# A change to a kernel

A Trainium2 kernel in raw Bass. Each change is traced through the code before it is run; then its result is given, and at the end why.

## The inputs

From the reference program:

~~~python
D_MODEL = 1024
BATCH = 1
SEQ = 256
DEPTH = 2
DEC_BATCH = 8
DEC_SEQ = 1
PAST_LEN = 2048
PAGE_SIZE = 128
N_AB_LAYERS = (DEPTH + 1) // 2
N_C_LAYERS = DEPTH // 2
CHUNK = 64
GLA_HEADS = 4
GLA_DK = D_MODEL // 2 // GLA_HEADS
GLA_DV = D_MODEL // GLA_HEADS
GLA_KEY = GLA_HEADS * GLA_DK
GLA_VAL = GLA_HEADS * GLA_DV
GLA_RANK = 16
GLA_NORMALIZER = 16.0
SSD_INNER = D_MODEL
SSD_HEADDIM = 64
SSD_HEADS = SSD_INNER // SSD_HEADDIM
SSD_STATE = 128
SSD_GROUPS = 2
SSD_CONV = 4
SSD_CONV_DIM = SSD_INNER + 2 * SSD_GROUPS * SSD_STATE
HG_EXPAND = 128
HG_HEADS = D_MODEL // HG_EXPAND
HG_F = HG_HEADS * HG_EXPAND
HG_I = D_MODEL
HG_DI = HG_I // HG_HEADS
N_EXPERTS = 16
N_GROUPS = 4
EXPERTS_PER_GROUP = N_EXPERTS // N_GROUPS
TOP_K = 2
D_FF_EXPERT = 512
ALPHA = (2 * DEPTH) ** 0.25
BETA = (8 * DEPTH) ** -0.25
EPS = 1e-5
AB_SPLITS = (GLA_KEY, GLA_KEY, GLA_VAL, GLA_VAL, GLA_RANK, SSD_INNER, SSD_CONV_DIM, SSD_HEADS)
AB_IN = sum(AB_SPLITS)
C_IN = sum(C_SPLITS)
~~~

The reference program's inputs, by name, type and shape:

~~~text
x_prompt: float32 [1, 256, 1024]
x_sample: float32 [8, 1, 1024]
state_gla: float32 [1, 8, 4, 128, 256]
state_ssd: float32 [1, 8, 16, 128, 64]
state_conv: float32 [1, 8, 3, 1536]
state_hgrn: float32 [1, 8, 8, 128, 128]
w_in_ab: float32 [1, 1024, 5664]
w_gk2: float32 [1, 16, 512]
b_gk2: float32 [1, 512]
gla_norm_w: float32 [1, 256]
conv_w: float32 [1, 4, 1536]
conv_b: float32 [1, 1536]
dt_bias: float32 [1, 16]
a_log: float32 [1, 16]
d_skip: float32 [1, 16]
ssd_norm_w: float32 [1, 1024]
w_out_ab: float32 [1, 2048, 1024]
w_in_c: float32 [1, 1024, 4096]
lower_bounds: float32 [2, 1024]
hg_norm_w: float32 [1, 128]
w_out_c: float32 [1, 1024, 1024]
router_w: float32 [1024, 16]
router_bias: float32 [16]
w_gate: float32 [2, 16, 1024, 512]
w_up: float32 [2, 16, 1024, 512]
w_down: float32 [2, 16, 512, 1024]
ln1_w: float32 [2, 1024]
ln1_b: float32 [2, 1024]
ln2_w: float32 [2, 1024]
ln2_b: float32 [2, 1024]
~~~

## The kernel

This version passes the check below. Parts that the changes do not touch are left out, as marked.

~~~python
import itertools
from contextlib import ExitStack
import concourse.bass as bass
from concourse import mybir
F32 = mybir.dt.float32
ALU = mybir.AluOpType
ACT = mybir.ActivationFunctionType
AX = mybir.AxisListType.X
P = 128
D = 1024
DC = D // P
NP = 256
NB = 8
T = NP + NB
# ... lines 15 to 39 left out
C_POINTS = [12] + [(DC * 12 + sum(C_FEED) * h + at) // DC
                   for h in range(8) for at in (sum(C_FEED[:4]), sum(C_FEED[:7]), sum(C_FEED))]
# ... lines 42 to 55 left out
AB_POINTS = [AB_GLA] + [(DC * AB_GLA + HEAD_POINTS[2] * h + at) // DC for h in range(4) for at in HEAD_POINTS]
# ... lines 57 to 63 left out
def ab_col(c):
    if c < Z0:
        return 128 * c
    return (3088 + 128 * (c - Z0)) if c < XS0 else 4112 + 128 * (c - XS0)
def trunk_program(nc, ins, outs):
# ... lines 69 to 74 stand in the diff
        sems = {}
        def sem(name):
            if name not in sems:
                sems[name] = ctx.enter_context(nc.semaphore(name))
            return sems[name]
        bank = [ctx.enter_context(nc.psum_tensor(f"bank{i}", [P, 512], F32)) for i in range(8)]
        ring = sb("ring", [P, SLOTS, SLOT_W])
        xT = sb("xT", [P, DC, T])
        A = sb("A", [P, AB_CHUNKS, T])
        W = sb("W", [P, 10880])
        ident = sb("ident", [P, P])
        ones = sb("ones", [P, P])
        mean_ones = sb("mean_ones", [P, P])
        causal = sb("causal", [P, P])
        restart = sb("restart", [P, NP])
        vecs = sb("vecs", [P, VEC_N])
# ... lines 91 to 94 left out
        small = sb("small", [16, 4])
        lbc = sb("lbc", [P, 3, 8])
        score = sb("score", [P, 3, E_N])
        gate = sb("gate", [P, 3, E_N])
        rt = sb("rt", [P, 8, 3, E_N])
        later = sb("later", [P, 16])
        itself = sb("itself", [P, 16])
        wins = sb("wins", [P, 8])
        quarter = sb("quarter", [P, E_N])
        strict = sb("strict", [P, P])
# ... lines 105 to 110 stand in the diff
                n *= s
            assert base + n <= W.shape[1]
            v = W[:, base:base + n]
            if len(shape) == 2:
                v = v.rearrange("p (a b) -> p a b", a=shape[0])
# ... lines 116 to 120 left out
        def place_of(n):
            return EXTRA if PLACE[n] == SLOTS else ring[:, PLACE[n], :]
        def chunks(n, k):
            return place_of(n).rearrange("p (c n) -> p c n", c=k)
        HALF = NB // 2
        def states(n, heads):
            return ring[:, PLACE[n], :].rearrange("p (b h v) -> p b h v", b=HALF, h=heads)
        AB_IN0, GLA_ST0, SSD_ST0, AB_OUT0, MOE0 = 0, 11, 13, 15, 19
# ... lines 129 to 144 left out
        HG_ST0 = C_IN0 + 4
        C_IN4 = HG_ST0 + 2
# ... lines 147 to 202 left out
        def gathered(eng, copy, i, g):
            eng.wait_ge(sem("gather_ready"), 4 * g + (i + 1))
            copy(xg.rearrange("p e c s -> p c e s")[:, 2 * i:2 * i + 2, :, 0:PCAP],
# ... lines 206 to 210 left out
        MOE_READ = ("moe_gate", "moe_up", "moe_down")
        @block.sync
        def _(sp):
            def last_reader(n):
# ... lines 215 to 223 stand in the diff
                    pair, i = divmod(n - MOE0, 6)
                    return MOE_READ[i // 2], 2 * (pair + 1)
# ... lines 226 to 232 stand in the diff
                    return "out1_ready", 4 * (n - C_OUT0 + 1)
                pair, i = divmod(n - MOE1, 6)
                return MOE_READ[i // 2], 2 * (PAIRS + pair + 1)
            def fill(n, src):
# ... lines 237 to 242 left out
                sp.dma_start(place_of(n), src).then_inc(sem(f"slot_filled{PLACE[n]}"), 16)
            def fill_half(n, half, src):
# ... lines 245 to 247 left out
                elif BEFORE[n] >= 0:
                    name, value = last_reader(BEFORE[n])
                    sp.wait_ge(sem(name), value - 1 + half if name in MOE_READ else value)
                sp.dma_start(place_of(n)[:, HALF_W * half:HALF_W * (half + 1)], src[:, HALF_W * half:HALF_W * (half + 1)]
                             ).then_inc(sem(f"{FILLED[half]}{PLACE[n]}"), 16)
            def fill_experts(n0, layer):
                for pair in range(PAIRS):
                    views = [expert_views(layer, bass.ds(2 * pair + j, 1)) for j in range(2)]
                    for i in range(3):
                        for half in range(2):
                            for j in range(2):
                                fill_half(n0 + 6 * pair + 2 * i + j, half, views[j][i])
            def fill_over(layer):
                sp.wait_ge(sem("over_known"), layer + 1)
                flag = sp.value_load(over[0:1, 0:1], min_val=0, max_val=1)
                with sp.If(flag > 0):
                    for name in MOE_READ:
                        sp.wait_ge(sem(name), 2 * PAIRS * (layer + 1))
                    with sp.Fori(0, E_N) as e:
                        sp.wait_ge(sem("over_read"), E_N * layer + e + 1)
                        for i, src in enumerate(expert_views(layer, bass.ds(e, 1))):
# ... lines 269 to 276 left out
            for g in range(11):
                fill(AB_IN0 + g, w_ab[g])
                if g == 1:
                    for i in range(2):
                        fill(GLA_ST0 + i, st_gla[i])
                if g == 2:
                    for i in range(2):
                        fill(SSD_ST0 + i, st_ssd[i])
# ... lines 285 to 290 left out
            for i in range(2):
                fill(HG_ST0 + i, st_hgrn[i])
# ... lines 293 to 307 left out
        gkg = sb("gkg", [P, 4, T])
        decx = sb("decx", [P, 8, NB])
        glan_half = sb("glan_half", [P, 2])
# ... lines 311 to 330 left out
        def head_area(h):
            b = 3072 * (h % 2)
            names = {}
            for i, n in enumerate(["G", "E1", "E2", "EL", "EG", "QD"]):
# ... lines 335 to 342 left out
        hms = sb("hms", [P, 2, 4])
        QS = area(9232, 2, NB)
        READ = area(9248, 512)
        def decode_state(layer, h, b):
            n0, heads = (HG_ST0, 8) if layer else (GLA_ST0, 4)
            return states(n0 + b // HALF, heads)[:, b % HALF, h, :]
        def ssd_state(g, b):
            return states(SSD_ST0 + b // HALF, 16)[:, b % HALF, 8 * g:8 * g + 8, :]
        def tokens(layer, dv):
            flat = A[:, Z0:Z0 + 2, :].rearrange("p a t -> p (a t)")[:, 0:512] if layer == 0 else HSQ[:, 256:512]
            return flat.rearrange("p (i v) -> p i v", v=dv)
        every32 = ident[:, :].rearrange("p (q r) -> p q r", r=32)[:, :, 0]
        def c_copied(eng, chunk):
# ... lines 356 to 366 stand in the diff
            return bank[4 if layer else 2]
        def read_turned(layer, J):
            return bank[4][:, 256:256 + J * NB] if layer else bank[2][:, 400:400 + J * NB]
        def spread_bank(pr):
            return bank[(5, 1, 2, 1)[pr]]
        def half_ready(eng, n, half):
            eng.wait_ge(sem(f"{FILLED[half]}{PLACE[n]}"), 16 * (NTH[n] if half else NTH_HALF[n]))
# ... lines 374 to 393 left out
        dtT_rows = sb("dtT", [P, 3, T])
        dtT = dtT_rows[0:16]
        @block.gpsimd
        def _(pool):
            st = Steps(pool, "pool_steps")
            st.add(pool.memset(ident[:, :], 0.0))
# ... lines 400 to 413 left out
            st.add(pool.affine_select(out=ident[:, :], in_=ident[:, :], compare_op=ALU.not_equal, fill=1.0, base=0,
# ... lines 415 to 432 left out
            def store_prompt_state(layer, h, dv, dst_p):
                pool.wait_ge(sem("heads_states_ready"), 4 * layer + h + 1)
                pool.dma_start(dst_p[0, 0, h], ST[:, h % 2, NC - 1, 0:dv]).then_inc(
                    sem(f"heads_prompt_state_stored{h % 2}"), 16)
# ... lines 437 to 442 stand in the diff
                for j in range(2):
                    t = gate_tanh(G0 + 2 * h + j)
                    st.add(pool.tensor_scalar(t, t, 1.0, glan_half[:, j:j + 1], ALU.add, ALU.mult))
                st.settle()
# ... lines 447 to 474 left out
            def decay_ssd(h):
                g, half = h // 2, h % 2
                if h == 0:
                    pool.wait_ge(sem("tm_steps"), 2)
                slot_ready(pool, SSD_ST0 + half)
                for b in range(HALF * half, HALF * (half + 1)):
                    s = ssd_state(g, b)
# ... lines 482 to 496 stand in the diff
            st.add(pool.memset(s_xdec[:, :], 0.0))
# ... lines 498 to 504 stand in the diff
                if g == 0:
                    gate_head_gla(2)
                    gate_head_gla(3)
                    pool.wait_ge(sem("conv_done"), len(CONV))
                    pool.dma_start(conv_rows, convout).then_inc(sem("conv_stored"), 16)
# ... lines 510 to 516 stand in the diff
                for e in range(4):
                    st.add(pool.tensor_copy(xg[:, e, :, PCAP:CAP], xT[:, :, NP:T]))
                st.settle()
                pool.sem_inc(sem("decode_inputs"), 1)
            def norm_adds(k, bcol):
                for i, c in enumerate(NORM_ADDS["pool"]):
# ... lines 523 to 526 left out
            stage_end(pool, 2)
            norm_adds(0, V_LN1B)
            stage_end(pool, 3)
            expert_start(0)
            norm_adds(1, V_LN2B)
# ... lines 532 to 554 stand in the diff
            pe.wait_ge(sem("consts_made"), 1)
            def project_small():
                pe.wait_ge(sem("w_small_loaded"), 16)
                for half in range(2):
                    pe.wait_ge(sem(f"x_loaded{half}"), 16)
                    for i in range(2):
                        for c in range(4 * half, 4 * half + 4):
                            mm = pe.matmul(bank[5 + i][0:16, 0:T], wsmall[:, c, 16 * i:16 * i + 16], xT[:, c, :],
                                           start=(c == 0), stop=(c == DC - 1))
                        if half == 1:
# ... lines 565 to 585 left out
                feed(HEAD_FEED[k])
            project_small()
            feed(DC)
            project_gates()
            feed(DC * (AB_AHEAD - 1))
# ... lines 591 to 599 stand in the diff
                    if h >= 1:
# ... lines 601 to 608 stand in the diff
                    pe.wait_ge(sem("heads_prepared"), n + 1)
                    if h >= 1:
                        pe.wait_ge(sem("heads_scores_masked"), n)
                    if h >= 2:
                        pe.wait_ge(sem("heads_reads_placed"), n - 1)
# ... lines 614 to 616 left out
                                       hb["E2"][:, s], hb["E1"][:, s], start=True, stop=True)
                    mm.then_inc(sem("heads_scores_ready"), 1)
                    for i in range(NC // 2):
                        s = slice(i * P, (i + 1) * P)
                        tr = pe.transpose(bank[3][:, s], hb["EL"][:, s], ident[:, :])
# ... lines 622 to 642 stand in the diff
                    pe.wait_ge(sem("heads_states_ready"), n + 1)
                    if h >= 1:
                        pe.wait_ge(sem("heads_out_placed"), n)
                    for i in range(2):
                        o = [bank[5][C * k:C * k + C, i * dv:(i + 1) * dv] for k in range(2)]
                        for k in range(2):
                            c = 2 * i + k
                            mm = pe.matmul(o[k], SC[:, h % 2, c * C:(c + 1) * C], hb["vtm"][:, i, 0:dv],
                                           start=True, stop=(c == 0))
                        for k in range(2):
                            c = 2 * i + k
                            if c > 0:
                                mm = pe.matmul(o[k], hb["QD"][:, c * C:(c + 1) * C], ST[:, h % 2, c - 1, 0:dv],
                                               start=False, stop=True)
                        if i == 1:
                            mm.then_inc(sem("heads_out_ready"), 1)
# ... lines 659 to 667 stand in the diff
                            mm = pe.matmul(bank[3][32 * q:32 * q + 32, i * dv:(i + 1) * dv],
                                           QS[:, h % 2, b:b + 1].to_broadcast([P, 32]), decode_state(layer, h, b),
                                           start=True, stop=True)
                    mm.then_inc(sem("heads_reads_ready"), 1)
                def turn_out(h):
                    n = H0 + h
                    pe.wait_ge(sem("heads_scaled"), n + 1)
                    for i in range(NB // 4):
                        for j in range(J):
                            mm = pe.matmul(read_turned(layer, J)[:, j * NB + 4 * i:j * NB + 4 * i + 4],
                                           READ[:, i * dv + j * P:i * dv + (j + 1) * P], every32, start=True, stop=True)
                    mm.then_inc(sem("heads_reads_turned"), 1)
                    for j in range(J):
                        for i in range(2):
                            tr = pe.transpose(bank[5][:, j * NP + i * P:j * NP + (i + 1) * P],
                                              tokens(layer, dv)[:, i, j * P:(j + 1) * P], ident[:, :])
                    tr.then_inc(sem("heads_out_turned"), 1)
                turn_v(0)
                if layer == 0:
                    feed(4)
                between()
# ... lines 689 to 700 stand in the diff
                    fill(h, 3)
# ... lines 702 to 711 stand in the diff
                    if h + 1 < nh:
                        update(h + 1)
                    fill(h, 10)
                    fill(h, 11)
                tail()
                turn_out(nh - 1)
            def decays_token_major():
                pe.wait_ge(sem("dt_steps"), 2)
                t = bank[6]
                for c in range(NCS):
                    s = slice(c * CS, (c + 1) * CS)
                    pe.transpose(t[:, 16 * c:16 * c + 16], dtT[:, 1, s], ident[0:16, 0:16])
                    pe.transpose(t[:, 32 + 16 * c:48 + 16 * c], dtT[:, 0, s], ident[0:16, 0:16])
                pe.transpose(t[0:NB, 64:80], dtT[:, 0, NP:T], ident[0:16, 0:16])
                for c in range(NCS):
                    pe.matmul(t[:, 80 + 16 * c:96 + 16 * c],
                              dtT[:, 1, (c + 1) * CS - 1:(c + 1) * CS].to_broadcast([16, P]), ident[0:16, 0:16],
                              start=True, stop=True)
                for b in range(NB):
                    mm = pe.matmul(t[:, 112 + 16 * b:128 + 16 * b],
                                   dtT[:, 2, NP + b:NP + b + 1].to_broadcast([16, P]), ident[0:16, 0:16],
# ... lines 733 to 741 left out
            for g in range(2):
# ... lines 743 to 746 left out
                for c in range(NCS):
                    s = slice(c * CS, (c + 1) * CS)
                    pe.transpose(bank[4][:, 256 + c * P:256 + (c + 1) * P], BT[:, s], ident[:, :])
                pe.transpose(bank[7][0:NB, 0:P], BT[:, NP:T], ident[:, :])
                for c in range(NCS):
                    s = slice(c * CS, (c + 1) * CS)
                    for j in range(4):
                        pe.transpose(bank[1 + c][:, j * P:(j + 1) * P], A[:, XS0 + 4 * g + j, s], ident[:, :])
                for j in range(4):
                    pe.transpose(bank[3][0:NB, j * P:(j + 1) * P], A[:, XS0 + 4 * g + j, NP:T], ident[:, :])
# ... lines 757 to 760 left out
                def spread_g(pr):
                    for i in range(2):
                        h = 8 * g + 2 * pr + i
                        mm = pe.matmul(spread_bank(pr)[:, i * NP:(i + 1) * NP],
                                       ident[:, h:h + 1].to_broadcast([P, P]), dtT_rows[:, 1, 0:NP],
# ... lines 766 to 797 left out
                for j in range(4):
                    h = 8 * g + 2 * j
                    for i in range(2):
                        mm = pe.matmul(bank[5][64 * i:64 * i + 64, j * P:(j + 1) * P],
                                       ident[:, h + i:h + i + 1].to_broadcast([P, 64]), dtT_rows[:, 2, CS:NP],
# ... lines 803 to 822 left out
                def reads(i):
                    for q in range(4):
                        b = 4 * i + q
                        mm = pe.matmul(bank[5 + 2 * i][32 * q:32 * q + 32, :], CT[:, NP + b:NP + b + 1].to_broadcast([P, 32]),
# ... lines 827 to 878 left out
            def experts(n0, layer):
# ... lines 880 to 886 left out
                def turn_tokens(i):
                    b, c0 = i // 2, 4 * (i % 2)
                    for c in range(c0, c0 + 4):
                        tr = pe.transpose(bank[4 + i][:, (c % 4) * P:(c % 4 + 1) * P],
                                          xT[:, c, b * P:(b + 1) * P], ident[:, :])
                    tr.then_inc(sem("xtm_turned"), 1)
                turn_tokens(0)
                pe.wait_ge(sem("moe_logits"), 3 * layer + 2)
                for b, n in enumerate((P, P, NB)):
# ... lines 896 to 900 left out
                def keep_clock(count):
                    for i in range(count):
                        pe.matmul(bank[0][:, 0:P], ident[:, :], causal[:, :], start=True, stop=True)
# ... lines 904 to 908 left out
                for i, last in enumerate((strict[:, :], ones[:, :])):
# ... lines 910 to 928 left out
                def gate_up(pair):
                    for i in range(2):
                        pe.wait_ge(sem(f"xg_copied{i}"), 2 * (GATHERS * layer + pair // 2 + 1))
                    for i in range(2):
                        for c in range(DC):
                            if c % 4 == 0:
                                for j in range(2):
                                    half_ready(pe, n0 + 6 * pair + 2 * i + j, c // 4)
                            for j in range(2):
                                mm = pe.matmul(bank[i][64 * j:64 * j + 64, :], xg[:, 2 * (pair % 2) + j, c, :],
                                               slot(n0 + 6 * pair + 2 * i + j, 8)[:, c, :], start=(c == 0), stop=(c == DC - 1))
                            if c % 4 == 3:
                                mm.then_inc(sem(MOE_READ[i]), 1)
                def turn_hidden(p):
                    pe.wait_ge(sem("moe_hidden"), p + 2)
                    for f in range(4):
                        tr = pe.transpose(bank[0][:, f * P:(f + 1) * P], hid[:, f * P:(f + 1) * P], ident[:, :])
                    tr.then_inc(sem("moe_turned"), 1)
                def down(pair, p):
# ... lines 948 to 952 left out
                    for i in range(2):
                        for j in range(2):
                            half_ready(pe, n0 + 6 * pair + 4 + j, i)
                        for f in range(4):
                            for j in range(2):
                                mm = pe.matmul(bank[4 + i][64 * j:64 * j + 64, :], hT[:, f * P + CAP * j:f * P + CAP * (j + 1)],
                                               slot(n0 + 6 * pair + 4 + j, 8)[:, 4 * i + f, :],
                                               start=(f == 0), stop=(f == 3))
                        mm.then_inc(sem("moe_down"), 1)
                def scatter(pair, p, half):
                    for i in range(2):
                        pe.wait_ge(sem(f"y_copied{i}"), p + 2)
                    for c in range(4 * half, 4 * half + 4):
# ... lines 966 to 969 left out
                def turn_weights(q0):
                    for q in range(q0, q0 + 4):
                        if q >= 4:
                            pe.wait_ge(sem("pt_copied"), 8 * layer + q - 3)
                        for b in range(2):
                            pe.transpose(bank[4 + q % 4][:, b * P:(b + 1) * P],
                                         WS[:, b, 2 * q:2 * q + 2, :].rearrange("p e s -> p (e s)"), ident[:, :])
                        pe.transpose(bank[4 + q % 4][:, NP:T], WS2[0:NB, 2 * q:2 * q + 2, :].rearrange("p e s -> p (e s)"),
                                     ident[0:NB, 0:NB]).then_inc(sem("pt_turned"), 1)
# ... lines 979 to 999 left out
                for half in range(2):
                    scatter(PAIRS - 1, L0 + PAIRS - 1, half)
# ... lines 1002 to 1005 left out
                with pe.If(flag > 0):
                    pe.wait_ge(sem("over_gates"), 3 * layer + 1)
                    for b in range(2):
                        tr = pe.transpose(bank[7][0:16, b * P:(b + 1) * P], rt[:, 6, b, :], ident[:, :])
                    tr.then_inc(sem("over_gates"), 1)
# ... lines 1011 to 1107 left out
        def _(act):
            def load(dst, src, name):
                act.dma_start(dst, src).then_inc(sem(name), 16)
# ... lines 1111 to 1139 left out
            def take_ab(m):
# ... lines 1141 to 1149 left out
                act.copy(A[:, c, :], ab_bank(m)[:, 0:T]).then_inc(sem("in0_copied"), 1)
# ... lines 1151 to 1171 left out
            take_ab(3)
            exps(0, 0)
            take_ab(4)
            take_ab(5)
# ... lines 1176 to 1187 stand in the diff
                    act.copy(hb["ktm"], bank[3][:, 0:NP].rearrange("p (i k) -> p i k", k=P)).then_inc(
                        sem("heads_kv_copied"), 1)
                def squares(h):
                    n = H0 + h
                    act.wait_ge(sem("heads_out_ready"), n + 1)
                    act.activation(HSQ[:, 0:2 * dv], bank[5][:, 0:2 * dv], ACT.Square, scale=dv ** -0.5).then_inc(
                        sem("heads_squared"), 1)
                    act.wait_ge(sem("heads_reads_ready"), n + 1)
                    act.activation(READ[:, 0:2 * dv], bank[3][:, 0:2 * dv], ACT.Square, scale=dv ** -0.5).then_inc(
                        sem("heads_squared"), 1)
                def roots(h):
                    n = H0 + h
# ... lines 1200 to 1203 left out
                def place_out(h):
                    o0 = VV0 + 2 * h if layer == 0 else 16 + h
                    act.wait_ge(sem("heads_out_turned"), H0 + h + 1)
                    act.copy(A[:, o0:o0 + J, 0:NP], bank[5][:, 0:J * NP].rearrange("p (j t) -> p j t", j=J)).then_inc(
                        sem("heads_out_placed"), 1)
                def decay_states(h):
                    if h == 0:
                        for i in range(2):
                            slot_ready(act, (HG_ST0 if layer else GLA_ST0) + i)
                    for b in range(NB):
                        s = decode_state(layer, h, b)
# ... lines 1215 to 1217 left out
                st.run(act.activation(decx[:, 0:nh, :], (gkg[:, 0:4, NP:T] if layer == 0 else A[:, 8:16, NP:T]), ACT.Exp))
# ... lines 1219 to 1222 left out
                for h in range(nh):
                    if h + 1 < nh:
# ... lines 1225 to 1228 left out
                    if h + 1 < nh:
                        copy_k(h + 1)
                    fill(h, 1)
                    if h + 2 < nh:
                        exps(layer, h + 2)
                    if h + 1 < nh:
# ... lines 1235 to 1241 left out
                place_out(nh - 1)
                act.wait_ge(sem("heads_out_placed"), H0 + nh)
            def copy_decays():
                act.wait_ge(sem("tm_steps"), 1)
                t = bank[6]
                st.add(act.copy(s_tm[:, :, :], t[:, 0:64].rearrange("p (a h) -> p a h", h=16)))
                st.add(act.copy(s_dd[0:NB, :], t[0:NB, 64:80]))
                st.add(act.copy(s_el[:, :, :], t[:, 80:112].rearrange("p (a h) -> p a h", h=16)))
                st.add(act.copy(s_egd[:, :, :], t[:, 112:240].rearrange("p (a h) -> p a h", h=16)))
# ... lines 1251 to 1261 left out
            for g in range(2):
                act.wait_ge(sem("ssd_turned"), g + 1)
                st.add(act.copy(s_bdec[0:NB, :], bank[7][0:NB, 0:P]))
                st.add(act.copy(s_btm[:, :, :], bank[4][:, 256:512].rearrange("p (c k) -> p c k", k=P)))
# ... lines 1266 to 1283 left out
                st.run(act.copy(s_S[:, 0, :], bank[7][:, :]))
                act.sem_inc(sem("ssd_state0"), 1)
                act.wait_ge(sem("eg_steps"), 2 * g + 1)
                st.run(act.copy(s_eg[:, :], bank[5][:, :]))
                act.sem_inc(sem("eg_steps"), 1)
                for i in range(2):
                    act.wait_ge(sem("ssd_reads_ready"), 2 * g + i + 1)
                    act.copy(s_read[:, i, :], bank[5 + 2 * i][:, :]).then_inc(sem("ssd_reads_copied"), 1)
# ... lines 1292 to 1318 left out
            def experts(layer):
                E0 = E_N * layer
                act.wait_ge(sem("moe_logits"), 3 * layer + 1)
                act.copy(logits4, bank[2][:, 0:T]).then_inc(sem("moe_logits"), 1)
# ... lines 1323 to 1328 left out
                for i in range(4):
                    act.wait_ge(sem("xtm_turned"), 4 * layer + i + 1)
                    act.copy(xtm[:, i // 2, (i % 2) * 512:(i % 2 + 1) * 512], bank[4 + i][:, :]).then_inc(
                        sem("xtm_copied"), 1)
                act.activation(xacc[:, :, :], xT[:, :, :], ACT.Copy, scale=ALPHA).then_inc(sem("moe_residual"), 1)
                for i in (0, 2):
                    gathered(act, act.copy, i, GATHERS * layer)
# ... lines 1336 to 1340 left out
                def turned(p):
                    act.wait_ge(sem("moe_turned"), p + 1)
                    act.copy(hT, bank[0][:, :]).then_inc(sem("hT_copied"), 1)
                def copies(pair, p):
                    if pair % 2 == 1 and pair + 1 < PAIRS:
                        for i in (0, 2):
                            gathered(act, act.copy, i, GATHERS * layer + pair // 2 + 1)
                    act.wait_ge(sem("moe_down"), 2 * p + 1)
                    act.copy(Y[:, 0:512], bank[4][:, :]).then_inc(sem("y_copied0"), 1)
                def weights_turned(q0):
                    for q in range(q0, q0 + 4):
                        act.wait_ge(sem("pt_turned"), 8 * layer + q + 1)
                        act.copy(PT[:, q, :], bank[4 + q % 4][:, 0:T]).then_inc(sem("pt_copied"), 1)
# ... lines 1354 to 1365 left out
                with act.If(flag > 0):
                    with act.Fori(0, E_N) as e:
# ... lines 1368 to 1370 left out
                        act.copy(ogb, bank[6][:, 0:NP]).then_inc(sem("over_sel"), 1)
# ... lines 1372 to 1414 left out
        def _(dve):
# ... lines 1416 to 1419 left out
            dve.tensor_reduce(quarter[:, :], ident[:, :].rearrange("p (q e) -> p e q", q=4)[:, 0:E_N, :], AX, ALU.add
# ... lines 1421 to 1472 left out
            def fill_ab(h, point):
# ... lines 1474 to 1476 left out
                    for _ in conv_steps(i):
                        pass
                if (h, point) == (0, "late"):
                    dve.wait_ge(sem("lb_steps"), 3)
# ... lines 1481 to 1489 stand in the diff
                    st.run(dve.tensor_tensor_scan(hb["G"], restart[:, :], ga(h)[:, 0:NP], 0.0, ALU.mult, ALU.add))
                    G4 = v4(hb["G"])
                    st.add(dve.tensor_tensor(v4(hb["E1"]), G4, G4[:, :, C // 2 - 1:C // 2].to_broadcast([P, NC, C]),
                                             ALU.subtract))
                    st.add(dve.tensor_tensor(v4(hb["EL"]), G4[:, :, C - 1:C].to_broadcast([P, NC, C]), G4, ALU.subtract))
                    st.settle()
                    dve.sem_inc(sem("heads_g_scanned"), 1)
                def prods(h):
                    hb = head_area(h)
                    dve.wait_ge(sem("heads_exps"), (H0 + h) + 1)
                    q_ready(h)
                    q, k = qa(h), ka(h)
# ... lines 1502 to 1510 left out
                def mask(h):
                    dve.wait_ge(sem("heads_scores_ready"), (H0 + h) + 1)
                    if layer == 1 and h == 0:
                        dve.wait_ge(sem("scores_cleared"), 1)
                    for k in range(2):
                        rows = slice(C * k, C * k + C)
                        st.add(dve.tensor_tensor(SC_BLOCKS[rows, NC // 2 * (h % 2):NC // 2 * (h % 2 + 1), rows],
                                                 score_bank(layer)[rows, 0:P].rearrange("p (i t) -> p i t", t=C),
                                                 causal[rows, rows].rearrange("p (o t) -> p o t", o=1)
                                                 .to_broadcast([C, NC // 2, C]), ALU.mult))
                    st.settle()
                    dve.sem_inc(sem("heads_scores_masked"), 1)
                def states(h):
                    hb, n = head_area(h), H0 + h
# ... lines 1525 to 1527 left out
                    for c in range(NC):
                        u = update_out(layer, dv, c)
                        if c == 0:
                            st.run(dve.tensor_copy(ST[:, h % 2, 0, 0:dv], u))
                        else:
# ... lines 1533 to 1548 stand in the diff
                        dve.wait_ge(sem("heads_squared"), 2 * n + i + 1)
                        red = dve.tensor_reduce(hms[:, h % 2, 2 * i:2 * i + 2],
                                                squares[:, 0:2 * dv].rearrange("p (i v) -> p i v", v=dv), AX, ALU.add)
                        st.add(red)
                    st.settle()
                    dve.sem_inc(sem("heads_sums"), 1)
                def scaled(h):
                    dve.wait_ge(sem("heads_roots"), H0 + h + 1)
                    for i in range(2):
                        st.add(dve.tensor_scalar(READ[:, i * dv:(i + 1) * dv], bank[3][:, i * dv:(i + 1) * dv],
                                                 hms[:, h % 2, 2 + i:3 + i], None, ALU.mult))
                    for i in range(2):
                        st.add(dve.tensor_scalar(tokens(layer, dv)[:, i, :], bank[5][:, i * dv:(i + 1) * dv],
# ... lines 1562 to 1564 left out
                def place_reads(h):
                    dve.wait_ge(sem("heads_reads_turned"), H0 + h + 1)
                    dve.tensor_copy(oa(h)[:, :, NP:T], read_turned(layer, J).rearrange("p (j b) -> p j b", j=J)).then_inc(
                        sem("heads_reads_placed"), 1)
                prep(0)
                prep(1)
                prods(0)
                mask(0)
# ... lines 1573 to 1595 stand in the diff
                    sums(h)
                    if h + 1 < nh:
                        states(h + 1)
                    scaled(h)
                    fill(h, "end")
                place_reads(nh - 1)
                dve.wait_ge(sem("heads_reads_placed"), H0 + nh)
# ... lines 1603 to 1610 left out
            for g in range(2):
                hs = slice(8 * g, 8 * g + 8)
                def per_head(a, n, w=64):
                    return a.rearrange("p (h o) -> p h o", o=1).to_broadcast([n, 8, w])
# ... lines 1615 to 1623 left out
                st.add(dve.tensor_tensor(s_g0[:, :, :], bank[4][:, 0:256].rearrange("p (c t) -> p c t", t=P),
                                         causal[:, :].rearrange("p (o t) -> p o t", o=1).to_broadcast([P, NCS, P]), ALU.mult))
                st.add(dve.tensor_tensor(
                    s_bmask[0:NB, :, :], s_bdec[0:NB, :].rearrange("p (o k) -> p o k", o=1).to_broadcast([NB, NB, P]),
                    ident[0:NB, 0:NB].rearrange("p (b o) -> p b o", o=1).to_broadcast([NB, NB, P]), ALU.mult))
# ... lines 1629 to 1665 left out
                for c in range(NCS):
                    st.run(dve.tensor_tensor(s_E[:, c, :, :], s_E[:, c, :, :],
                                             s_g0[:, c, :].rearrange("p (o t) -> p o t", o=1).to_broadcast([P, 8, P]), ALU.mult))
# ... lines 1669 to 1732 left out
            def route(layer):
# ... lines 1734 to 1737 left out
                tt(sel, score[:, :, :], rbias[:, :].rearrange("p (o e) -> p o e", o=1).to_broadcast([P, 3, E_N]), ALU.add)
                def each(t, n):
                    return t.rearrange("p n (e o) -> p n e o", o=1).to_broadcast([P, n, 4, 4])
                def other(t, n):
                    return t.rearrange("p n (o j) -> p n o j", o=1).to_broadcast([P, n, 4, 4])
                def turned(t):
                    return t.rearrange("p n e j -> p n j e")
                def table(t, n):
                    return t[:, :].rearrange("p (n e j) -> p n e j", n=1, e=4).to_broadcast([P, n, 4, 4])
                def wins_of(k, n):
                    return wins[:, 4 * k:4 * k + 4].rearrange("p (n e) -> p n e", n=1).to_broadcast([P, n, 4])
# ... lines 1749 to 1772 left out
                st.run(dve.tensor_tensor(oh.rearrange("p b (g i) -> p b g i", i=4), top.rearrange("p b (g i) -> p b g i", i=4),
                                         gsel.rearrange("p b (g o) -> p b g o", o=1).to_broadcast([P, 3, 4, 4]), ALU.mult))
# ... lines 1775 to 1778 left out
                tt(gate[:, :, :], gate[:, :, :], mx.to_broadcast([P, 3, E_N]), ALU.mult)
# ... lines 1780 to 1783 left out
                def one_hot(e0, e1):
                    for b in range(2):
                        st.add(dve.tensor_tensor(
                            SLOT1[:, b, e0:e1, :],
                            iota[:, :].rearrange("p (o s) -> p o s", o=1).to_broadcast([P, e1 - e0, CAP]),
                            place[:, b, e0:e1].rearrange("p (e o) -> p e o", o=1).to_broadcast([P, e1 - e0, CAP]),
# ... lines 1790 to 1804 left out
                def weigh(b):
                    st.run(dve.tensor_tensor(
                        WS[:, b, :, :], SLOT1[:, b, 0:E_N, :],
                        gate[:, b, :].rearrange("p (e o) -> p e o", o=1).to_broadcast([P, E_N, CAP]), ALU.mult))
                    st.add(dve.memset(WS[:, b, :, PLIM:CAP], 0.0))
                def weigh_decode():
                    st.run(dve.memset(WS2[0:NB, :, :], 0.0))
                    st.run(dve.tensor_tensor(
                        WS2[0:NB, :, PCAP:CAP],
                        ident[0:NB, 0:NB].rearrange("p (o s) -> p o s", o=1).to_broadcast([NB, E_N, NB]),
                        gate[0:NB, 2, :].rearrange("p (e o) -> p e o", o=1).to_broadcast([NB, E_N, NB]), ALU.mult))
# ... lines 1816 to 1822 left out
            def experts(layer):
# ... lines 1824 to 1858 left out
                with dve.If(flag > 0):
# ... lines 1860 to 1862 left out
                    with dve.Fori(0, E_N) as e:
                        x = E0 + e
                        dve.tensor_copy(osel, ident[0:16, bass.ds(e, 1)].to_broadcast([16, P])).then_inc(sem("over_sel"), 1)
# ... lines 1866 to 1912 left out
_OUTS = {"y": (128, 8, 264), "gla_p": (1, 1, 4, 128, 256), "ssd_p": (2, 128, 512), "conv_rows": (128, 12, 11),
         "hg_p": (1, 1, 8, 128, 128), "gla_s": (2, 128, 4096), "ssd_s": (2, 128, 4096), "conv_old": (8, 2, 1536),
         "hg_s": (2, 128, 4096)}
def kernel(**inputs):
    import numpy as np
    import concourse.bacc as bacc
# ... lines 1919 to 1936 left out
    laid = {
# ... lines 1938 to 1949 left out
        "conv_cols": conv.reshape(29, 12, P).transpose(2, 1, 0),
        "heads16": np.stack([v["dt_bias"][0], v["a_log"][0]], axis=1),
        "w_oab": by_partition(v["w_out_ab"][0], 256),
        "w_c": by_partition(v["w_in_c"][0].reshape(D, 32, P)[:, C_ORDER].reshape(D, 32 * P), 512),
# ... lines 1954 to 1960 stand in the diff
        arrays[f"in_{name}"] = a
        ins.append(nc.dram_tensor(f"in_{name}", a.shape, mybir.dt.from_np(a.dtype), kind="ExternalInput").ap())
    for name, shape in _OUTS.items():
        outs.append(nc.dram_tensor(f"out_{name}", shape, F32, kind="ExternalOutput").ap())
# ... lines 1965 to 1971 left out
    return (y[None, :NP], y[NP:, None], o["gla_p"], ssd_p, conv[None, None, :3], o["hg_p"],
            states_of(o["gla_s"], NB, 4, 256), states_of(o["ssd_s"], NB, SSD_HEADS, 64), conv_s,
            states_of(o["hg_s"], NB, 8, 128))
~~~

## The check

Each version is built for the chip and then run in the instruction-level simulator with its race detector on. The run must end, and the outputs must be finite and agree with the reference within bounds. A version can fail by a data race, a semaphore race, a deadlock, NaN or inf, wrong values, a read of memory that it has not written, or a refusal by the build. The simulator fills memory that was never written with NaN and refuses most reads of bytes that still belong to an earlier tile.

## Change 1, to the kernel above

~~~diff
--- before.py
+++ after.py
@@ -69,6 +69,7 @@
     (x_cols, st_gla, st_ssd, state_conv, st_hgrn, w_ab, w_small, w_gk2, vectors, conv_cols, heads16, w_oab, w_c,
      w_oc, w_gate, w_up, w_down) = ins
     (y_cols, gla_p, ssd_p, conv_rows, hg_p, gla_s, ssd_s, conv_old, hg_s) = outs
+    v_rows = [nc.dram_tensor(f"v_rows{i}", (nh, NB, dv), F32, kind="Internal").ap() for i, (nh, dv) in enumerate(((4, 256), (8, 128)))]
     with ExitStack() as ctx:
         def sb(name, shape, dt=F32):
             return ctx.enter_context(nc.sbuf_tensor(name, shape, dt))
@@ -105,6 +106,8 @@
         iota = sb("iota", [P, 64])
         over = sb("over", [P, 1], mybir.dt.int32)
         eps_col = sb("eps_col", [P, 1])
+        dec_v = sb("dec_v", [NB, 256])
+        spread = sb("spread", [P, 2048])
         def area(base, *shape):
             n = 1
             for s in shape:
@@ -215,9 +218,9 @@
                 if n < GLA_ST0:
                     return "in0_ready", 4 * (n + 1)
                 if n < SSD_ST0:
-                    return "gla_stored", 32
+                    return "states_stored", 32
                 if n < AB_OUT0:
-                    return "ssd_stored", 32
+                    return "states_stored", 64
                 if n < MOE0:
                     return "out0_ready", 2 * (n - AB_OUT0 + 1)
                 if n < C_IN0:
@@ -226,7 +229,7 @@
                 if n < HG_ST0:
                     return "in1_ready", 4 * (n - C_IN0 + 1)
                 if n < C_IN4:
-                    return "hg_stored", 32
+                    return "states_stored", 96
                 if n < C_OUT0:
                     return "in1_ready", 4 * (n - C_IN4 + 5)
                 if n < MOE1:
@@ -356,11 +359,15 @@
             eng.wait_ge(sem("in1_copied"), C_ORDER.index(chunk) + 1)
         def c_bank(m):
             return bank[1 + 6 * (m % 2)]
-        def dec_update(b, dv):
-            at = b * dv % 512
-            return bank[6][:, at:at + dv]
-        def quarters(layer, q):
-            return [q] if layer == 0 else [q // 2] if q % 2 == 0 else []
+        def v_home(layer, h):
+            return 0 if layer == 0 else h % 2
+        def v_spread(layer, h, b):
+            if layer == 0:
+                return spread[:, 256 * b:256 * (b + 1)]
+            at = 1024 * (h % 2) + 128 * b
+            return spread[:, at:at + 128]
+        def v_loads(layer, h):
+            return h + 1 if layer == 0 else (4 if h % 2 == 0 else 0) + h // 2 + 1
         def update_out(layer, dv, c):
             return bank[((0, 2) if layer else (0, 1))[c % 2]][:, c // 2 * dv:(c // 2 + 1) * dv]
         def score_bank(layer):
@@ -437,6 +444,19 @@
             def prompt_states_stored(heads):
                 for i in range(2):
                     pool.wait_ge(sem(f"heads_prompt_state_stored{i}"), 16 * heads // 2)
+            def spread_v(layer, h, dv):
+                n = 4 * layer + h
+                pool.wait_ge(sem("heads_kv_copied"), 3 * n + 2)
+                pool.dma_start(v_rows[layer][h], dec_v[:, 0:dv]).then_inc(sem("heads_rows_stored"), 16)
+                pool.wait_ge(sem("heads_rows_stored"), 16 * (n + 1))
+                if layer == 0 and h >= 1:
+                    pool.wait_ge(sem("heads_dec_updated"), 2 * n)
+                if layer == 1 and h >= 2:
+                    pool.wait_ge(sem("heads_dec_updated"), 2 * (n - 1))
+                at = 1024 * v_home(layer, h)
+                pool.dma_start(spread[:, at:at + NB * dv],
+                               v_rows[layer][h:h + 1].rearrange("o b v -> o (b v)").to_broadcast([P, NB * dv])).then_inc(
+                    sem(f"heads_dec_spread{v_home(layer, h)}"), 16)
             def gate_head_gla(h):
                 pool.wait_ge(sem("in0_tanh"), GATED.index(G0 + 2 * h + 1) + 1)
                 chunk_copied(pool, G0 + 2 * h + 1)
@@ -482,15 +502,20 @@
                     st.add(pool.tensor_tensor(s, s, s_egd[:, b, 8 * g:8 * g + 8].rearrange("p (h o) -> p h o", o=1)
                                               .to_broadcast([P, 8, 64]), ALU.mult))
                 st.settle()
-            def store_states(n0, heads, dst, name):
+            def store_states(nth, n0, dst):
+                if nth:
+                    pool.wait_ge(sem("states_stored"), 32 * nth)
                 for i in range(2):
-                    pool.dma_start(dst[i], place_of(n0 + i)).then_inc(sem(name), 16)
+                    pool.dma_start(dst[i], place_of(n0 + i)).then_inc(sem("states_stored"), 16)
             pool.wait_ge(sem("vectors_loaded"), 32)
             st.run(pool.tensor_scalar(glan_half[:, :], cols[:, V_GLAN:V_GLAN + 2], 0.5, None, ALU.mult))
             pool.dma_start(conv_old, state_conv[0, :, 1:3]).then_inc(sem("conv_stored"), 16)
+            spread_v(0, 0, 256)
             for h in range(4):
                 decay_ssd(h)
                 store_prompt_state(0, h, 256, gla_p)
+                if h + 1 < 4:
+                    spread_v(0, h + 1, 256)
             gate_head_gla(0)
             prompt_states_stored(4)
             stage_end(pool, 1)
@@ -498,7 +523,7 @@
             st.add(pool.memset(s_bmask[:, :, :], 0.0))
             st.settle()
             pool.sem_inc(sem("ssd_rows_cleared"), 1)
-            store_states(GLA_ST0, 4, gla_s, "gla_stored")
+            store_states(0, GLA_ST0, gla_s)
             gate_head_gla(1)
             for g in range(2):
                 gate_z(4 * g, 4 * g + 4)
@@ -510,7 +535,7 @@
                 pool.wait_ge(sem("ssd_prompt_state"), g + 1)
                 pool.dma_start(ssd_p[g], s_S[:, 1, :]).then_inc(sem("ssd_p_stored"), 16)
             pool.wait_ge(sem("ssd_state_used"), 2)
-            store_states(SSD_ST0, 16, ssd_s, "ssd_stored")
+            store_states(1, SSD_ST0, ssd_s)
             pool.wait_ge(sem("ssd_p_stored"), 32)
             pool.wait_ge(sem("conv_stored"), 32)
             def expert_start(layer):
@@ -532,23 +557,25 @@
             stage_end(pool, 4)
             st.run(pool.memset(SC_BLOCKS, 0.0))
             pool.sem_inc(sem("scores_cleared"), 1)
+            spread_v(1, 0, 128)
             for h in range(8):
                 store_prompt_state(1, h, 128, hg_p)
+                if h + 1 < 8:
+                    spread_v(1, h + 1, 128)
                 if h in (2, 4, 6):
                     gate_head_hg(h // 2 - 1)
             for h in range(3, 8):
                 gate_head_hg(h)
             prompt_states_stored(12)
             pool.wait_ge(sem("heads_reads_ready"), 12)
-            store_states(HG_ST0, 8, hg_s, "hg_stored")
+            store_states(2, HG_ST0, hg_s)
             stage_end(pool, 5)
             norm_adds(2, V_LN1B + 8)
             stage_end(pool, 6)
             expert_start(1)
             norm_adds(3, V_LN2B + 8)
             stage_end(pool, 7)
-            for name in ("gla_stored", "ssd_stored", "hg_stored"):
-                pool.wait_ge(sem(name), 32)
+            pool.wait_ge(sem("states_stored"), 96)
         @block.tensor
         def _(pe):
             pe.sem_inc(sem("over_read"), 1)
@@ -591,9 +618,6 @@
             pe.wait_ge(sem("gkz_ready"), 1)
             def gated_heads(layer, nh, dv, qa, ka, va, v_ready, between, fill, tail=lambda: None):
                 H0, J = 4 * layer, dv // P
-                per = 512 // dv
-                F = NB // per
-                F0 = 16 * layer
                 def turn_v(h):
                     n = H0 + h
                     v_ready(h)
@@ -601,8 +625,10 @@
                         pe.wait_ge(sem("heads_states_ready"), n)
                     for i in range(NC // 2):
                         for j in range(J):
-                            tr = pe.transpose(bank[0][:, i * dv + j * P:i * dv + (j + 1) * P],
-                                              va(h, j)[:, i * P:(i + 1) * P], ident[:, :])
+                            pe.transpose(bank[0][:, i * dv + j * P:i * dv + (j + 1) * P],
+                                         va(h, j)[:, i * P:(i + 1) * P], ident[:, :])
+                    for j in range(J):
+                        tr = pe.transpose(bank[6][0:NB, j * P:(j + 1) * P], va(h, j)[:, NP:T], ident[:, :])
                     tr.then_inc(sem("heads_v_turned"), 1)
                 def scores(h):
                     hb, n = head_area(h), H0 + h
@@ -622,21 +648,12 @@
                     tr.then_inc(sem("heads_k_turned"), 1)
                 def update(h):
                     hb = head_area(h)
-                    pe.wait_ge(sem("heads_kv_copied"), 2 * (H0 + h) + 2)
+                    pe.wait_ge(sem("heads_kv_copied"), 3 * (H0 + h) + 3)
                     for c in range(NC):
                         rows = slice(C * (c % 2), C * (c % 2) + C)
                         mm = pe.matmul(update_out(layer, dv, c), hb["ktm"][rows, c // 2, :], hb["vtm"][rows, c // 2, 0:dv],
                                        start=True, stop=True)
                     mm.then_inc(sem("heads_updates_ready"), 1)
-                def decode(h, q):
-                    for i in quarters(layer, q):
-                        if i >= 1:
-                            pe.wait_ge(sem("heads_dec_updated"), F0 + F * h + i)
-                        for b in range(per * i, per * (i + 1)):
-                            for j in range(J):
-                                tr = pe.transpose(dec_update(b, dv)[:, j * P:(j + 1) * P],
-                                                  va(h, j)[:, NP + b:NP + b + 1].to_broadcast([P, P]), ident[:, :])
-                        tr.then_inc(sem("heads_dec_spread"), 1)
                 def outputs(h):
                     hb, n = head_area(h), H0 + h
                     pe.wait_ge(sem("heads_scores_masked"), n + 1)
@@ -659,9 +676,9 @@
                         else:
                             fill(h, 8)
                     pe.wait_ge(sem("heads_queries"), n + 1)
-                    pe.wait_ge(sem("heads_dec_updated"), F0 + F * (h + 1))
+                    pe.wait_ge(sem("heads_dec_updated"), 2 * (n + 1))
                     if h + 1 < nh:
-                        pe.wait_ge(sem("heads_kv_copied"), 2 * n + 4)
+                        pe.wait_ge(sem("heads_kv_copied"), 3 * n + 6)
                     for i in range(NB // 4):
                         for q in range(4):
                             b = 4 * i + q
@@ -689,12 +706,10 @@
                 scores(0)
                 update(0)
                 for h in range(nh):
-                    decode(h, 0)
                     fill(h, 0)
                     if h + 1 < nh:
                         turn_v(h + 1)
                     fill(h, 1)
-                    decode(h, 1)
                     fill(h, 2)
                     if h >= 1:
                         turn_out(h - 1)
@@ -702,10 +717,8 @@
                     if h + 1 < nh:
                         scores(h + 1)
                     fill(h, 4)
-                    decode(h, 2)
                     fill(h, 5)
                     fill(h, 6)
-                    decode(h, 3)
                     fill(h, 7)
                     outputs(h)
                     fill(h, 9)
@@ -1176,12 +1189,14 @@
             bound_tanh()
             def gated_heads(layer, nh, dv, between, fill, late_fill):
                 H0, J = 4 * layer, dv // P
-                per = 512 // dv
                 def copy_v(h):
                     hb = head_area(h)
                     act.wait_ge(sem("heads_v_turned"), (H0 + h) + 1)
                     act.copy(hb["vtm"][:, :, 0:dv], bank[0][:, 0:2 * dv].rearrange("p (i v) -> p i v", v=dv)).then_inc(
                         sem("heads_kv_copied"), 1)
+                    if H0 + h >= 1:
+                        act.wait_ge(sem("heads_rows_stored"), 16 * (H0 + h))
+                    act.copy(dec_v[:, 0:dv], bank[6][0:NB, 0:dv]).then_inc(sem("heads_kv_copied"), 1)
                 def copy_k(h):
                     hb = head_area(h)
                     act.wait_ge(sem("heads_k_turned"), (H0 + h) + 1)
@@ -1481,9 +1496,6 @@
                     st.run(dve.tensor_scalar(lbc[:, 1, :], lbc[:, 0, :], -0.25, 0.25, ALU.mult, ALU.add))
             def gated_heads(layer, nh, dv, qa, ka, ga, oa, scale, q_ready, fill):
                 H0, J = 4 * layer, dv // P
-                per = 512 // dv
-                F = NB // per
-                F0 = 16 * layer
                 v4 = lambda t: t.rearrange("p (c t) -> p c t", t=C)
                 def prep(h):
                     hb = head_area(h)
@@ -1533,16 +1545,15 @@
                             st.run(dve.scalar_tensor_tensor(ST[:, h % 2, c, 0:dv], ST[:, h % 2, c - 1, 0:dv],
                                                             hb["EG"][:, (c + 1) * C - 1:(c + 1) * C], u, ALU.mult, ALU.add))
                     dve.sem_inc(sem("heads_states_ready"), 1)
-                def decode(h, q):
-                    if q == 0:
+                def decode(h, half):
+                    if half == 0:
                         dve.wait_ge(sem("heads_decayed"), H0 + h + 1)
-                    for i in quarters(layer, q):
-                        dve.wait_ge(sem("heads_dec_spread"), F0 + F * h + i + 1)
-                        for b in range(per * i, per * (i + 1)):
-                            s = decode_state(layer, h, b)
-                            up = dve.scalar_tensor_tensor(s, dec_update(b, dv), ka(h)[:, NP + b:NP + b + 1], s,
-                                                          ALU.mult, ALU.add)
-                        up.then_inc(sem("heads_dec_updated"), 1)
+                        dve.wait_ge(sem(f"heads_dec_spread{v_home(layer, h)}"), 16 * v_loads(layer, h))
+                    for b in range(4 * half, 4 * half + 4):
+                        s = decode_state(layer, h, b)
+                        up = dve.scalar_tensor_tensor(s, v_spread(layer, h, b), ka(h)[:, NP + b:NP + b + 1], s,
+                                                      ALU.mult, ALU.add)
+                    up.then_inc(sem("heads_dec_updated"), 1)
                 def sums(h):
                     n = H0 + h
                     for i, squares in enumerate((HSQ, READ)):
@@ -1573,23 +1584,21 @@
                 queries(0)
                 states(0)
                 for h in range(nh):
-                    decode(h, 0)
                     if h == 0:
                         prods(1)
+                    decode(h, 0)
                     fill(h, "first")
-                    decode(h, 1)
                     if h >= 1:
                         place_reads(h - 1)
                     fill(h, "scores")
                     if h + 1 < nh:
                         mask(h + 1)
-                    decode(h, 2)
+                    decode(h, 1)
                     if h + 1 < nh:
                         queries(h + 1)
                     if h + 2 < nh:
                         prep(h + 2)
                     fill(h, "late")
-                    decode(h, 3)
                     if h + 2 < nh:
                         dve.wait_ge(sem("heads_out_ready"), H0 + h + 1)
                         prods(h + 2)
@@ -1954,7 +1963,7 @@
         "w_oc": by_partition(v["w_out_c"][0], 512),
         "w_gate": experts_of(v["w_gate"]), "w_up": experts_of(v["w_up"]), "w_down": experts_of(v["w_down"]),
     }
-    nc = bacc.Bacc("TRN2", target_bir_lowering=False, num_devices=1)
+    nc = bacc.Bacc("TRN2", target_bir_lowering=False, num_devices=1, dynamic_dma_scratch_size=4096)
     arrays, ins, outs = {}, [], []
     for name, a in laid.items():
         a = np.ascontiguousarray(a)
~~~

### Trace

1. The hunks, in order.
 - A DRAM pair `v_rows` is added, [4,8,256] and [8,8,128], with SBUF `dec_v` [8,256] and `spread` [128,2048].
 - SP's `last_reader` moves to one semaphore `states_stored`, at 32, 64 and 96.
 - `dec_update` and `quarters` go; `v_home`, `v_spread` and `v_loads` come.
 - Pool gains `spread_v`: store to DRAM, then a broadcast load, with `heads_rows_stored` and `heads_dec_spread0/1`. `store_states` is chained.
 - PE: `turn_v` also transposes decode columns into `bank[6][0:NB, ...]`; `decode` goes; waits on `heads_kv_copied` become multiples of 3.
 - ACT: `copy_v` also copies bank 6 to `dec_v`.
 - DVE: `decode` becomes two halves reading `spread`.
 - The builder gets `dynamic_dma_scratch_size=4096`.

2. Does `states_stored` mix two stores? `store_states(0)` reaches 32. `store_states(1)` waits for 32 before issuing and reaches 64, and `store_states(2)` waits for 64 and reaches 96. SP's thresholds 32, 64 and 96 are each the full count of everything issued so far. The DMA page of the Trainium skill warns that early engine increments of a later DMA can fill a count; here the waits on 32 and 64 keep a later store from being issued early. Clean.

3. Are the counts of `heads_kv_copied` right? For head n, ACT increments at `vtm` (3n+1), `dec_v` (3n+2) and `ktm` (3n+3). Pool waits for 3n+2: head 0 at 2, head 5 at 17, head 11 at 35. PE `update` waits for 3n+3, and `outputs` for 3n+6, which is `ktm` of head n+1. All match.

4. Can `dec_v` be overwritten while it is stored? `copy_v` for n ≥ 1 waits for `heads_rows_stored` at 16n, which is the completion of stores 0 to n-1. Pool has one row store in flight, because it waits for 16(n+1) before loading from DRAM. That wait also orders the DRAM read after the DRAM write. Both closed.

5. Does `spread` get reused too early? In layer 0, head h waits for `heads_dec_updated` at 2n: head 3 at 6, meaning both halves of heads 0 to 2. In layer 1, head 2 (n = 6) waits for 10, meaning heads n = 0 to 4; the last, n = 4, is layer 1 head 0, the earlier user of half 0. Head 7 (n = 11) waits for 20, through n = 9, the earlier user of half 1. Layer 1 head 0 has no such wait, but Pool has first stored the GLA states and passed stage 4, after PE's `outputs(3)` waited for 8. Loads on semaphore 0: layer 0 gives 1 to 4, layer 1 even heads give 5 to 8; semaphore 1 gives 1 to 4. `v_loads` returns those numbers. Ranges fit: 8·256 = 2048 in layer 0, and 1024 + 1024 in layer 1.

6. Is there a cycle between Pool and DVE? Pool stores prompt state h after `states(h)`, then spreads v of h+1. DVE needs that in `decode(h+1, 0)`, after `states(h+1)`. `spread_v` of h+1 needs `copy_v(h+1)`, whose `turn_v(h+1)` waits for `heads_states_ready` of head h, and in layer 0 also needs `decode(h)`. `decode(h, 1)` stands behind `mask(h+1)`, whose scores PE issues ahead of `outputs(h)`. No loop shows in the printed lines. The gate waits inside Pool's layer 1 loop are left out.

7. Operand legality: the transpose takes [128,8] and writes 8 partitions of fp32 PSUM, like the existing `bank[7][0:NB, 0:P]` one. ACT reads PSUM and writes SBUF, and Pool touches only SBUF and DRAM. The broadcast repeats a source, which the DMA page allows. Space: new buffers take 1024 + 8192 = 9216 bytes per partition; if the named scratch falls from the 16384 the Trainium skill gives to 4096, 12288 are freed. The total cannot be formed from the printed code.

8. Who else uses bank 6 near `turn_v`? Between heads: `turn_v(h+1)` overwrites what ACT copied for head h, but PE has already passed `update(h)`, with `heads_kv_copied` at 3n+3, after that copy. Closed from head 1 on.

9. The first head in layer 0 differs. The old code first wrote bank 6 in `decode(0, 0)`, after `between()`, `scores(0)` and `update(0)`. The new first write is in `turn_v(0)`, ahead of `feed(4)` and `between()`. Bank 6 also serves `decays_token_major`: `t = bank[6]`, columns 0 to 239, started by `pe.wait_ge(sem("dt_steps"), 2)` only. ACT's `copy_decays` reads those columns after `tm_steps` 1.

10. Where does `decays_token_major` run? Its call is left out. Pool's `decay_ssd(0)` waits for `tm_steps` 2 before `store_prompt_state(0, 0)`, and the prompt state slots are only two (`h % 2`), so it must run early in layer 0. PE's and ACT's `between` parameters are the natural place.
 - If it runs in `between()`: PE writes [0:8, 0:256] of bank 6, then the decay transposes and matmuls write columns 0 to 239 of the same quadrant. ACT's `act.copy(dec_v[:, 0:dv], bank[6][0:NB, 0:dv])` must come between. The printed waits of the decay routine name only `dt_steps`; nothing printed makes PE wait for `heads_kv_copied` 2 there. The first such wait is `update(0)`, later.
 - If it runs before `turn_v(0)`: PE's new transpose overwrites `t` without a printed wait for ACT's `copy_decays`.

11. Might another wait cover it? `turn_v(0)` waits through `v_ready`, `heads_states_ready` only for later heads, and `gkz_ready`. `project_small` also left dt in `bank[6][0:16, 0:T]`; the consumer lines are left out. The removed order had `update(0)`'s wait on copied k in front of the first decode write to bank 6, a protection the new write lacks. The PSUM page also makes simultaneous TensorE write and ScalarE read on one bank and quadrant a collision, even at disjoint columns.

12. Weighing: semaphore counts, `spread`, `dec_v` and DRAM reuse close. The open place is bank 6 around head 0 of layer 0, where a PE write and an ACT read lack a printed edge in either placement. A hidden wait could supply one. The forecast is a data race on bank 6, ahead of any wrong decode value it would cause.

Verdict before the run: it fails with a data race (chance of passing: 36 in 100).

### Result

The version failed with a data race.

~~~text
PsumBankConflict: PSUM bank conflict (core 0): Activation READ(bank6) and the earlier PE WRITE(bank6) both use PSUM bank 6, partitions 0-31, and nothing orders them: the earlier instruction is PE instruction #90 and engine Activation is only synchronized with PE instructions through #74.
Prior Instruction I-1091 :  PE Matmult out=[dt.float32@bank6_set+176:[[512, 128], [1, 16]]] in=[dt.float32@ident_set:[[128, 16], [1, 16]], dt.float32@dtT_set+788:[[792, 16], [0, 128]]] start_tensor_calc=True stop_tensor_calc=True tile_size=(32, 128) tile_position=(0, 0) 
Current Instruction I-5276 : ACT TensorCopy out=[dt.float32@dec_v_set:[[256, 8], [1, 256]]] in=[dt.float32@bank6_set:[[512, 8], [1, 256]]]  update:S[heads_kv_copied]++1
~~~

## Trying a fix

Step 10's first placement is the fault: the write at `bank6_set+176` is `decays_token_major`'s `112 + 16 * b` with b = 4, PE #90, while ACT's `dec_v` copy knows PE only through #74. PE must wait for `heads_kv_copied` at 2 before those writes.

~~~diff
--- before.py
+++ after.py
@@ -731,4 +731,5 @@
             def decays_token_major():
                 pe.wait_ge(sem("dt_steps"), 2)
+                pe.wait_ge(sem("heads_kv_copied"), 2)
                 t = bank[6]
                 for c in range(NCS):
~~~

Count 2 is reached only when the `vtm` and `dec_v` copies of head 0 are complete, so the decay writes follow the read of bank 6. A deadlock would need that copy to depend on the decays, yet ACT was synchronized only through #74 when it read, before #90. The count of 3 comes after `scores(0)`. Later heads keep `update(h)` as their edge. A second fault in the left-out gate waits remains the main risk. Chance of passing: 77 in 100.

The patched version passed the check.

The run confirms that the wait for 2 orders the `dec_v` copy before the decay writes, with no deadlock; the patched version was not run on a chip. The patch cures the fault and keeps the whole change. It gives up the overlap of the decay transposes and matmuls with head 0's `vtm` and `dec_v` copies. The same wait could also stand in layer 0 directly after `turn_v(0)`, where it would hold back `feed(4)` too.

## Why change 1 failed

The deciding rule is the PSUM page's: accesses of two engines to one bank and quadrant must be ordered. Queue order on PE does not supply that against an ACT read. Before the change the decay writes had no `dec_v` reader to wait for, and the first decode write came after `between()`. On a chip, accesses that overlap in time risk `PSUM_COLLISION` and wrong reads, and a late ACT copy would take decay values as v.

The trace in hindsight. The forecast was right, and steps 9 and 10 decided it. Step 9's statement that the old code first wrote bank 6 in `decode(0, 0)` holds only for the decode writes, since `project_small` had written that bank before. Step 10 rested on a left-out call and guessed "the natural place"; the result settles its first branch, in which the decay matmuls follow `turn_v(0)`. Its second branch, decays before the turn, is not what the message shows. Step 11's doubt about a covering wait is settled: none covers #90. Step 8's claim for later heads agrees with the patched version, which keeps bank 6 there. Steps 2 to 7 name no fault, and the patched version keeps those lines.

To carry over. When a write to a shared PSUM bank moves ahead of a stage it used to follow, list every other access to that bank and quadrant, and check that each is ordered against the new write and its reader. A later write, even on the writing engine, must be ordered after the reader's copy, by its own wait or an earlier one, and not only after its own inputs.
